# Scheduling changes in the two attention layers: staging slots for the layer-1 value tiles, placement of the probability transposes in the last layer-0 head, and deferral of the layer-1 rotary query work

A Trainium2 kernel in Tile, reviewed for correctness before it was run.

## The reference

~~~python
import math
import jax, jax.numpy as jnp
from jax import lax
import numpy as np
D_MODEL = 1024
BATCH = 1
SEQ = 1024
DEPTH = 2
N_MIXERS = 2
RMS_EPS = 1e-6
ROPE_THETA = 10000.0
Q_BLOCK = 128
MAX_POS_OFFSET = 4096
DA_HEADS = 8
DA_QK_DIM = 64
DA_V_DIM = 2 * DA_QK_DIM
DA_WIDTH = DA_HEADS * DA_V_DIM
MLA_HEADS = 8
MLA_Q_LORA = 384
MLA_KV_LORA = 256
MLA_NOPE = 128
MLA_ROPE = 64
MLA_V = 128
MLA_WIDTH = MLA_HEADS * MLA_V
MLA_IN = MLA_Q_LORA + MLA_KV_LORA + MLA_ROPE + MLA_WIDTH
kernel_name = "hybrid_diffattn_mla_adaln_encoder"
def _rmsnorm(x, g):
    xf = x.astype(jnp.float32)
    y = xf * lax.rsqrt(jnp.mean(xf * xf, axis=-1, keepdims=True) + RMS_EPS)
    return (y * g.astype(jnp.float32)).astype(x.dtype)
def _rope(x, positions):
    d = x.shape[-1]
    half = d // 2
    inv = ROPE_THETA ** (-jnp.arange(half, dtype=jnp.float32) / half)
    ang = positions.astype(jnp.float32)[..., None] * inv
    cos = jnp.cos(ang)[:, :, None, :]
    sin = jnp.sin(ang)[:, :, None, :]
    xf = x.astype(jnp.float32)
    x1, x2 = xf[..., :half], xf[..., half:]
    out = jnp.concatenate([x1 * cos - x2 * sin, x2 * cos + x1 * sin], axis=-1)
    return out.astype(x.dtype)
def _to_blocks(t):
    b, s = t.shape[:2]
    t = t.reshape((b, s // Q_BLOCK, Q_BLOCK) + t.shape[2:])
    return jnp.moveaxis(t, 1, 0)
def _from_blocks(t):
    t = jnp.moveaxis(t, 0, 1)
    return t.reshape((t.shape[0], t.shape[1] * t.shape[2]) + t.shape[3:])
def _lambda_init(layer_idx):
    return 0.8 - 0.6 * math.exp(-0.3 * layer_idx)
def _modulation(c, ada_w, ada_b):
    mod = jax.nn.silu(c) @ ada_w + ada_b
    shift, scale, gate = jnp.split(mod[:, None, :], 3, axis=-1)
    return shift, scale, gate
def _diff_attention(h, positions, w_in, lam_q1, lam_k1, lam_q2, lam_k2, subln_g, w_out, lambda_init):
    b, s, _ = h.shape
    proj = h @ w_in
    q, k, v, z = jnp.split(proj, [DA_WIDTH, 2 * DA_WIDTH, 3 * DA_WIDTH], axis=-1)
    q = _rope(q.reshape(b, s, 2 * DA_HEADS, DA_QK_DIM), positions)
    k = _rope(k.reshape(b, s, 2 * DA_HEADS, DA_QK_DIM), positions)
    q = q.reshape(b, s, DA_HEADS, 2, DA_QK_DIM)
    k = k.reshape(b, s, DA_HEADS, 2, DA_QK_DIM)
    v = v.reshape(b, s, DA_HEADS, DA_V_DIM)
    f32 = jnp.float32
    lam = (jnp.exp(jnp.sum(lam_q1.astype(f32) * lam_k1.astype(f32)))
           - jnp.exp(jnp.sum(lam_q2.astype(f32) * lam_k2.astype(f32))) + lambda_init)
    scale = DA_QK_DIM ** -0.5
    def block(qb):
        sc = jnp.einsum('bqhcd,bkhcd->bhcqk', qb, k, preferred_element_type=f32) * scale
        p = jax.nn.softmax(sc, axis=-1)
        p = p[:, :, 0] - lam * p[:, :, 1]
        return jnp.einsum('bhqk,bkhd->bqhd', p.astype(v.dtype), v)
    o = _from_blocks(lax.map(block, _to_blocks(q)))
    o = _rmsnorm(o, subln_g) * (1.0 - lambda_init)
    o = o.reshape(b, s, DA_WIDTH) * jax.nn.silu(z)
    return o @ w_out
def _mla(h, positions, w_in, q_a_norm_g, w_q_b, kv_a_norm_g, w_kv_b, w_out):
    b, s, _ = h.shape
    proj = h @ w_in
    q_a, c_kv, k_pe, z = jnp.split(
        proj, [MLA_Q_LORA, MLA_Q_LORA + MLA_KV_LORA, MLA_Q_LORA + MLA_KV_LORA + MLA_ROPE], axis=-1)
    q = (_rmsnorm(q_a, q_a_norm_g) @ w_q_b).reshape(b, s, MLA_HEADS, MLA_NOPE + MLA_ROPE)
    q_nope = q[..., :MLA_NOPE]
    q_pe = _rope(q[..., MLA_NOPE:], positions)
    k_pe = _rope(k_pe[:, :, None, :], positions)[:, :, 0]
    kv = (_rmsnorm(c_kv, kv_a_norm_g) @ w_kv_b).reshape(b, s, MLA_HEADS, MLA_NOPE + MLA_V)
    k_nope, v = kv[..., :MLA_NOPE], kv[..., MLA_NOPE:]
    scale = (MLA_NOPE + MLA_ROPE) ** -0.5
    f32 = jnp.float32
    def block(args):
        qn, qp = args
        sc = (jnp.einsum('bqhd,bkhd->bhqk', qn, k_nope, preferred_element_type=f32)
              + jnp.einsum('bqhr,bkr->bhqk', qp, k_pe, preferred_element_type=f32)) * scale
        p = jax.nn.softmax(sc, axis=-1)
        return jnp.einsum('bhqk,bkhd->bqhd', p.astype(v.dtype), v)
    o = _from_blocks(lax.map(block, (_to_blocks(q_nope), _to_blocks(q_pe))))
    o = o.reshape(b, s, MLA_WIDTH) * jax.nn.silu(z)
    return o @ w_out
def setup_inputs(seed: int = 0) -> dict:
    key = jax.random.key(seed)
    ks = jax.random.split(key, 24)
    f32 = jnp.float32
    nrm = lambda k, shape, fan_in: jax.random.normal(k, shape, f32) * (fan_in ** -0.5)
    gain = lambda k, n: 1.0 + 0.02 * jax.random.normal(k, (n,), f32)
    D = D_MODEL
    x = jax.random.normal(ks[0], (BATCH, SEQ, D), f32)
    c = jax.random.normal(ks[1], (BATCH, D), f32)
    offs = jax.random.randint(ks[2], (BATCH, 1), 0, MAX_POS_OFFSET, dtype=jnp.int32)
    positions = offs + jnp.arange(SEQ, dtype=jnp.int32)[None, :]
    return {
        "x": x,
        "c": c,
        "positions": positions,
        "ada_w0": nrm(ks[3], (D, 3 * D), D),
        "ada_b0": 0.02 * jax.random.normal(ks[4], (3 * D,), f32),
        "norm_g0": gain(ks[5], D),
        "w_in0": nrm(ks[6], (D, 4 * DA_WIDTH), D),
        "lam_q1": 0.1 * jax.random.normal(ks[7], (DA_QK_DIM,), f32),
        "lam_k1": 0.1 * jax.random.normal(ks[8], (DA_QK_DIM,), f32),
        "lam_q2": 0.1 * jax.random.normal(ks[9], (DA_QK_DIM,), f32),
        "lam_k2": 0.1 * jax.random.normal(ks[10], (DA_QK_DIM,), f32),
        "subln_g": gain(ks[11], DA_V_DIM),
        "w_out0": nrm(ks[12], (DA_WIDTH, D), DA_WIDTH),
        "ada_w1": nrm(ks[13], (D, 3 * D), D),
        "ada_b1": 0.02 * jax.random.normal(ks[14], (3 * D,), f32),
        "norm_g1": gain(ks[15], D),
        "w_in1": nrm(ks[16], (D, MLA_IN), D),
        "q_a_norm_g": gain(ks[17], MLA_Q_LORA),
        "w_q_b": nrm(ks[18], (MLA_Q_LORA, MLA_HEADS * (MLA_NOPE + MLA_ROPE)), MLA_Q_LORA),
        "kv_a_norm_g": gain(ks[19], MLA_KV_LORA),
        "w_kv_b": nrm(ks[20], (MLA_KV_LORA, MLA_HEADS * (MLA_NOPE + MLA_V)), MLA_KV_LORA),
        "w_out1": nrm(ks[21], (MLA_WIDTH, D), MLA_WIDTH),
        "final_norm_g": gain(ks[22], D),
    }
def reference(x, c, positions,
              ada_w0, ada_b0, norm_g0, w_in0, lam_q1, lam_k1, lam_q2, lam_k2, subln_g, w_out0,
              ada_w1, ada_b1, norm_g1, w_in1, q_a_norm_g, w_q_b, kv_a_norm_g, w_kv_b, w_out1,
              final_norm_g):
    ada_w = (ada_w0, ada_w1)
    ada_b = (ada_b0, ada_b1)
    norm_g = (norm_g0, norm_g1)
    for i in range(DEPTH):
        shift, scale, gate = _modulation(c, ada_w[i], ada_b[i])
        h = _rmsnorm(x, norm_g[i]) * (1.0 + scale) + shift
        if i % N_MIXERS == 0:
            y = _diff_attention(h, positions, w_in0, lam_q1, lam_k1, lam_q2, lam_k2,
                                subln_g, w_out0, _lambda_init(i))
        else:
            y = _mla(h, positions, w_in1, q_a_norm_g, w_q_b, kv_a_norm_g, w_kv_b, w_out1)
        x = x + gate * y
    return _rmsnorm(x, final_norm_g)
_drawn_inputs = setup_inputs
def setup_inputs(seed=0):
    import zlib
    import numpy as np
    out = dict(_drawn_inputs(seed))
    spreads = {}
    factors = {'ada_b0': 2.765,
     'norm_g0': 6.017,
     'lam_q1': 200.0,
     'lam_k1': 64.0,
     'lam_q2': 8.0,
     'lam_k2': 8.0,
     'subln_g': 6.983,
     'ada_b1': 4.924,
     'norm_g1': 8.0,
     'q_a_norm_g': 8.0,
     'kv_a_norm_g': 8.0,
     'final_norm_g': 19.962}
    for name, (base, spread) in spreads.items():
        noise = np.random.default_rng([zlib.crc32(name.encode()), seed]).standard_normal(out[name].shape)
        drawn = base * np.exp(spread * noise) if base else spread * noise
        out[name] = __import__('jax').numpy.asarray(drawn.astype(out[name].dtype))
    for name, factor in factors.items():
        out[name] = (out[name] * factor).astype(out[name].dtype)
    return out
~~~

## The kernel before

This version passed the check below.

Parts that the change does not touch are left out, as marked.

~~~python
import math
from contextlib import ExitStack, nullcontext
import numpy as np
import concourse.bass as bass
import concourse.tile as tile
from concourse import mybir
from concourse._compat import with_exitstack
from concourse.masks import make_identity
F32 = mybir.dt.float32
F32R = mybir.dt.float32r
I32 = mybir.dt.int32
BF16 = mybir.dt.bfloat16
AF = mybir.ActivationFunctionType
ALU = mybir.AluOpType
AX = mybir.AxisListType
PSUM = bass.MemoryType.PSUM
DRAM = bass.MemoryType.DRAM
P = 128
D = 1024
T = 1024
NT = T // P
KT = D // P
HF = 512
NH = 8
QL = 384
KVL = 256
EPS = 1e-6
_W = [("norm_g0", KT), ("ada_bsh0", KT), ("ada_bsc0", KT), ("norm_g1", KT), ("ada_bsh1", KT),
      ("ada_bsc1", KT), ("subln_g", 1), ("q_a_norm_g", 3), ("kv_a_norm_g", 2), ("inv", 1), ("ada_bg0", KT), ("ada_bg1", KT)]
VEC, NVEC = {}, 0
for _n, _c in _W:
    VEC[_n] = (NVEC, _c)
    NVEC += _c
DEF = 7
ROT = 3
FILL0 = ((1, 2, 1, 1, 1, 0), (1, 1, 1, 1, 1, 1)) * 3 + ((1, 2, 1, 1, 1, 0), (1, 1, 1, 1, 1, 0))
FILL1 = ((1, 0, 1, 0), (0, 1, 0, 0)) * 4
SPL1 = 2
Z_PRE = 16
V_LATE = 6
MODS = (2, 2, 2, 2, 0, 0, 0, 0)
MODS_K = 4
V1_AT = (3, 3)
NORM_AT = 5
PRE0 = (0, 0, 0, 0, 1, 2, 2, 3, 2, 2, 2)
PRE1 = (0, 0, 0, 0, 0, 0, 0, 1, 1, 1, 1)
LAST1 = (((0, 1), 0, HF), ((2,), 0, HF), ((3,), 0, 256), ((3,), 256, HF))
Z_LAST = 2
FILL7 = ((0, 1, 2, 1, 1, 0),) + ((0, 1, 1, 1, 1, 0),) * 2
G_WAIT = 5
G1_AT = 7
VB = (3, 3)
WV1 = 3
ADA_B = 4
X1_AT = 6
HL_V = (0, 1)
SKEW1 = 3
X_ACT0 = (0, 2)
X_CUT = 256
WARM = (8, 9)
SIN_AT = (4, 5, 7)
FIN_LAG = 1
SKEW = 1
PADL = 96 // 4
PADR = 96 // 4
GUARD = 2.0 ** 40
FMAX = 3.4028e38
LAM0 = 0.8 - 0.6 * math.exp(-0.3 * 0)
SC0 = 64 ** -0.5
SC1 = 192 ** -0.5
def f32v(ap):
    return ap.bitcast(F32)
@with_exitstack
def trunk(ctx: ExitStack, tc: tile.TileContext, A, out):
    nc = tc.nc
    SP, PE, V, S, G = nc.sync, nc.tensor, nc.vector, nc.scalar, nc.gpsimd
    def pool(stack, name, bufs=1, side="left", space=None):
        kw = dict(name=name, bufs=bufs, reuse_waits="tile")
        if space is not None:
            kw["space"] = space
            if space == DRAM:
# ... lines 82 to 84 left out
        return stack.enter_context(tc.tile_pool(**kw))
# ... lines 86 to 88 left out
    padl.tile([P, PADL], F32, name="padl")
    pst = ExitStack()
    ps = None
    NB = {}
    psa = pool(ctx, "psacc", bufs=1, space=PSUM)
    turn = 0
    def psum(name, **tags):
        nonlocal ps, turn
        pst.close()
        NB.clear()
        NB.update(tags)
        turn = 0
        ps = pool(pst, name, bufs=1, space=PSUM)
    def bank(tag, name, shape=None):
        nonlocal turn
        if tag == "acc":
            turn += 1
            if (turn - 1) % (2 + NB.get("accx", 0)) < 2:
                return psa.tile([P, HF], F32, name=name, tag="acc", bufs=2)
            tag = "accx"
        return ps.tile(shape or [P, HF], F32, name=name, tag=tag, bufs=NB[tag])
    dr = pool(ctx, "dr", bufs=1, space=DRAM)
    padr = pool(ctx, "padr", side="right")
    padr.tile([P, PADR], F32, name="padr")
    wst = pool(ctx, "wst", side="right")
    vS = [[dr.tile([4, 2, P, 2, 4, P], F32, name=f"vS{l}_{f}") for f in range(2)] for l in range(2)]
    oF = [dr.tile([NH, 2, P, HF], F32, name=f"oF{l}") for l in range(2)]
    tS = [dr.tile([7, 4, P, HF], F32, name=f"tS{l}") for l in range(2)]
    sS = [dr.tile([4, 2, P, HF], F32, name=f"sS{l}") for l in range(2)]
    x1S = dr.tile([NT, P, D], F32, name="x1S")
    zS = dr.tile([NH, 2, P, HF], F32, name="zS")
    gateS = [dr.tile([D], F32, name=f"gateS{l}") for l in range(2)]
    ident = const.tile([P, P], F32, name="ident")
    make_identity(nc, ident)
    ones = const.tile([P, P], F32, name="ones")
    V.memset(ones, 1.0)
    cosT = const.tile([P, T], F32, name="cosT")
    sinT = const.tile([P, T], F32, name="sinT")
    vec = const.tile([P, NVEC], F32, name="vec")
# ... lines 128 to 132 left out
    for l in range(2):
        a_ = const.tile([P, KT], F32, name=f"moda{l}")
        b_ = const.tile([P, KT], F32, name=f"modb{l}")
        mods.append((part(f"norm_g{l}"), part(f"ada_bsh{l}"), part(f"ada_bsc{l}"), a_, b_))
    g8 = const.tile([P, 1], F32, name="g8")
    V.tensor_scalar(g8, part("subln_g"), 0.5 * (1.0 - LAM0) * math.sqrt(P) / GUARD, None, op0=ALU.mult)
    qag, kvg, inv = part("q_a_norm_g"), part("kv_a_norm_g"), part("inv")
    neglam = const.tile([P, 1], F32, name="neglam")
    mhalf = const.tile([P, 4], F32, name="mhalf")
    V.memset(mhalf, -0.5)
    def rsqrt(w, n):
        y = sm.tile([P, n], F32, name="rq_y")
# ... lines 145 to 157 left out
    def fetch_strip(srcs, nks):
        raws = []
        for src, nk in zip(srcs, nks):
            raw = wst.tile([P, HF], F32, name="wraw", tag="wraw", bufs=2)
# ... lines 162 to 171 left out
    def split_raw(raw, nk, wp=None, pair_of=None):
# ... lines 173 to 176 left out
        else:
            h_ = (wp or wst).tile([P, HF], F32R, name="wh", tag="whl", bufs=4 if wp else 6)
            l_ = (wp or wst).tile([P, HF], F32R, name="wl", tag="whl", bufs=4 if wp else 6)
        with behind("S"):
            cp = S.copy(h_[:, :n], raw[:, :n])
        sub = (V if pair_of else G).tensor_sub(l_[:, :n], raw[:, :n], f32v(h_[:, :n]))
        if not pair_of:
            in_turn(sub)
        for k in range(nk):
# ... lines 186 to 208 left out
    def gen_strips(items, ready):
        n = len(ready)
        raws = items[n][0]()
        for i, (_, rhs, consume) in enumerate(items):
# ... lines 213 to 215 left out
            for half in range(2):
                for k, _ in enumerate(gen_half(w, rhs, half, lambda acc, half=half, consume=consume: consume(acc, half))):
                    if half == 1 and k in at:
                        for a, b in zip(nxt, split_raw(*raws.pop(0))):
                            a += b
                        if not raws and i + 2 < len(items):
                            raws = items[i + 2][0]()
                            at = at[: at.index(k) + 1]
# ... lines 224 to 248 left out
    def rope(rp, acc, half, scale, eng=G, add=V):
        cs = slice(half * HF, half * HF + HF)
        raw = rp.tile([P, HF], F32, name="rp_raw", tag="rp", bufs=6)
        sw = rp.tile([P, HF], F32, name="rp_sw", tag="rp", bufs=6)
        r = rp.tile([P, HF], F32, name="rp_r", tag="rp", bufs=6)
# ... lines 254 to 260 left out
        if eng is G:
            in_turn(r_)
        def rot():
            in_turn(G.tensor_mul(sw, sw, sinT[:, cs]))
            if add is G:
                in_turn(G.tensor_add(r, r, sw))
        def fin():
            if add is not G:
                with behind("V"):
                    V.tensor_add(r, r, sw)
            return r
        return rot, fin
    def stack_k(t, r):
        with behind("S"):
# ... lines 275 to 287 left out
    def store_v(l, sp, acc, tt, fh, tag="vst", bufs=None):
        v = sp.tile([P, 2, HF], F32R, name="v_hl", tag=tag, bufs=bufs or VB[l])
# ... lines 290 to 296 left out
    def load_v(vp, l, h):
        vt = []
        for th in range(2):
            t = vp.tile([P, 2, 4, P], F32R, name="vt", tag="vt", bufs=3)
            SP.dma_start(f32v(t), vS[l][h // 4][h % 4, th])
            vt.append(t)
        return vt
    def transpose_p(p, pth, ptl, t, kh):
        tr = bank("tr", "tr", [P, 4, P])
# ... lines 306 to 310 left out
        mk["V"] = V.tensor_sub(ptl[kh][:, :, dst], tr, f32v(pth[kh][:, :, dst])).ins
    def pv(o_, vt, pth, ptl, kh):
        for j in range(4):
            mm3(o_, vt[kh][:, 0, j, :], vt[kh][:, 1, j, :], pth[kh][:, j, :], ptl[kh][:, j, :], kh + j == 0, kh * 4 + j == NT - 1)
    def alloc_pt(ap_):
        pth = [ap_.tile([P, 4, 2 * P], F32R, name="pth", tag="pt", bufs=6) for _ in range(2)]
        ptl = [ap_.tile([P, 4, 2 * P], F32R, name="ptl", tag="pt", bufs=6) for _ in range(2)]
        return pth, ptl
    def softmax_part(ap_, s_ps, zs, bufs=3):
        nm = sm.tile([P, 1], F32, name="nm")
        mk["V"] = V.reduce_max(nm, s_ps, axis=AX.X, negate=True).ins
        e = ap_.tile([P, T], F32, name="e", tag="e", bufs=bufs) if ap_ else s_ps
        mk["S"] = S.activation(e, s_ps, AF.Exp, bias=nm, scale=1.0, accum_out=zs).ins
        return e
    def bcast_rows(sp, y, tag, bufs):
        d_ = dr.tile([HF], F32, name="bc_d", tag="bcd", bufs=4)
        SP.dma_start(d_.rearrange("(p t) -> p t", p=P), y)
        b = sp.tile([P, HF], F32, name="bc_s", tag=tag, bufs=bufs)
# ... lines 329 to 332 left out
    def mod_load(src, mp, nb, tag="ada"):
        w = mp.tile([P, D], F32, name="ada", tag=tag, bufs=nb)
# ... lines 335 to 365 left out
    def h_chunk(l, xn4, k, dst, hp, sub=G, wide=False, act=False, f32=None):
# ... lines 367 to 377 left out
        tmp = f32.rearrange("p (j q) -> p j q", j=4) if f32 is not None else hp.tile([P, n, P], F32, name="h32", tag="h32", bufs=2)
# ... lines 379 to 386 left out
    h0 = [[(Hp.tile([P, HF], F32R, name=f"h0h{k}_{f}"), Hp.tile([P, HF], F32R, name=f"h0l{k}_{f}")) for f in range(2)] for k in range(KT)]
# ... lines 388 to 395 left out
    def load_x(half, j):
        if half == 1 and j > 1:
            x_ = [wp.tile([P, HF], F32, name="xth", tag="rp", bufs=6) for _ in range(2)]
        else:
            x_ = [p1.tile([P, D], F32, name="xt", tag="xt", bufs=6)]
# ... lines 401 to 404 left out
    def sq_piece(piece, dst, on_act):
        n = piece.shape[1]
        if on_act:
            junk = p1.tile([P, D], BF16, name="junk", tag="junk", bufs=1)
            return S.activation(junk[:, :n], piece, AF.Square, accum_out=dst)
        junk = p1.tile([P, D], BF16, name="junk2", tag="h32", bufs=2)
        return V.tensor_tensor_reduce(out=junk[:, :n], in0=piece, in1=piece, scale=1.0, scalar=0.0, op0=ALU.mult, op1=ALU.add, accum_out=dst)
    def sq_halves(pieces, dst):
        other = sm.tile([P, 1], F32, name="xs2")
# ... lines 414 to 416 left out
    def fetch_wv(src):
        raw = p1b.tile([P, HF], F32, name="wvr", tag="wvr", bufs=2)
# ... lines 419 to 422 left out
    def split_wv(raw, eng=G):
        h_ = p1b.tile([P, HF], F32R, name="wvh", tag="wv", bufs=16)
        l_ = p1b.tile([P, HF], F32R, name="wvl", tag="wv", bufs=16)
# ... lines 426 to 433 left out
    crow = p1.tile([P, D], F32, name="crow", tag="ada", bufs=ADA_B)
    th = p1.tile([P, D], F32, name="cth", tag="ada", bufs=ADA_B)
# ... lines 436 to 442 left out
    posi = p1.tile([P, 256], I32, name="posi", tag="rot", bufs=3)
    ang = p1.tile([P, 256], F32, name="ang", tag="rot", bufs=3)
    kk = p1.tile([P, 256], F32, name="kk", tag="rot", bufs=3)
    def angles():
# ... lines 447 to 449 left out
        MAGIC = float(1.5 * 2 ** 23)
# ... lines 451 to 453 left out
        PI = float(np.float32(3.1415925))
# ... lines 455 to 472 left out
    c2 = pg.tile([P, D], F32, name="c2")
    y0 = [None] * 4
    ss0 = sm.tile([P, 4], F32, name="xss")
# ... lines 476 to 487 left out
    tabS = [dr.tile([4, 32, 256], F32, name=f"tabS{i}") for i in range(3)]
    nsin = p1.tile([P, 256], F32, name="nsin", tag="rot", bufs=3)
# ... lines 490 to 511 left out
    def ada_pair():
        t = p1.tile([P, 2, HF], F32R, name="wq0", tag="ada", bufs=ADA_B)
# ... lines 514 to 575 left out
    ssa, ssb = [sm.tile([P, 2], F32, name="xss") for _ in range(2)]
# ... lines 577 to 579 left out
    with tc.issue_after(h_chunk.act):
        for j in range(2):
            sx = sm.tile([P, 1], F32, name="xs2")
# ... lines 583 to 621 left out
    KS, QS, GZ = {}, {}, {}
    def k_done(h):
        def f(acc, half):
            rot, fin = rope(wp, acc, half, 1.0, *[G if h else V] * 2)
            def g():
                t = a0a.tile([P, 2, HF], F32R, name="ks", tag="ks", bufs=4)
# ... lines 628 to 630 left out
            sum_ = [lambda: r.append(fin()), None] if h else []
            side.add(*[None] * ROT, rot, *[None] * (DEF - 1 - ROT), *sum_, g)
        return f
    def q_done(h):
        def f(acc, half):
            rot, fin = rope(wp, acc, half, SC0, *[G if h else V] * 2)
            def g():
                qa = a0a.tile([P, 2, HF], F32R, name="qa", tag="qs", bufs=4)
                qb = a0a.tile([P, 2, HF], F32R, name="qb", tag="qs", bufs=4)
# ... lines 640 to 642 left out
            sum_ = [lambda: r.append(fin()), None] if 0 < h < 5 else []
            side.add(*[None] * ROT, rot, *[None] * (DEF - 1 - ROT - (h == NH - 1)), *sum_, g)
        return f
    def silu_gate(tp, acc):
        th = tp.tile([P, HF], F32, name="zth", tag="rp", bufs=6)
        gz = wst.tile([P, HF], F32, name="gz", tag="gz", bufs=3)
# ... lines 649 to 680 left out
    lam4 = p1b.tile([P, 4, 64], F32, name="lam4", tag="lam", bufs=1)
    with tc.issue_after(mod_load.last):
        SP.dma_start(lam4, A["lam"].to_broadcast([P, 4, 64]))
    lp = sm.tile([P, 2], F32, name="lp")
# ... lines 685 to 692 left out
    with tc.issue_after(split_wv.last):
        for t in pend[:4]:
            t()
    turn = 0
    stream0.step(Z_PRE)
    def q_tile(h, half, ti, zz, ep, mid=lambda i: None):
        ql = slice(ti * P, (ti + 1) * P)
        zs = [zz[:, ti : ti + 1], sm.tile([P, 1], F32, name="z1")]
        es = []
        qa, qb = QS[h][half]
        for c in range(2):
            s_ps = bank("sc", "s", [P, T])
            for src, fst in ((qa, True), (qb, False)):
                for kc in range(2):
                    PE.matmul(s_ps[:, kc * HF : (kc + 1) * HF], src[:, c, ql], KS[h][kc][:, c, :], start=fst, stop=not fst)
            with tc.issue_after(combined[-1]) if c == 0 and combined else nullcontext():
                es.append(softmax_part(None if c else ep, s_ps, zs[c], 1 if ep is a0a else 3))
# ... lines 710 to 717 left out
    for tt in range(8):
        if tt == V_LATE:
            psum("ps2", sc=2, tr=1, pv=1)
            zz0 = sm.tile([P, 4], F32, name="zz")
# ... lines 722 to 734 left out
    for n, nb in (("osq", 4), ("o", 2)):
        a0b.tile([P, HF], F32, name=n, tag=n, bufs=nb)
# ... lines 737 to 759 left out
    def subln(o, sq, zz, half, h, dst):
# ... lines 761 to 764 left out
        def rest():
            pt = Y[0] if dst is not None else ssq_at[0] if ssq_at else bank("acc", "ssq")
            for j in range(4):
                PE.matmul(pt[:, j : j + 1], sq[:, j * P : (j + 1) * P], ones[:, 0:1], start=True, stop=True)
            w = sm.tile([P, 4], F32, name="sl_w")
            fin = sm.tile([P, 4], F32, name="sl_f")
            V.tensor_mul(fin, zz, zz)
            V.scalar_tensor_tensor(out=w, in0=fin, scalar=P * EPS / GUARD ** 2, in1=pt[:, 0:4], op0=ALU.mult, op1=ALU.add)
            V.scalar_tensor_tensor(out=fin, in0=fin, scalar=FMAX / GUARD ** 2, in1=w, op0=ALU.mult, op1=ALU.is_ge)
            V.tensor_scalar(w, w, 3.0e38, None, op0=ALU.min)
            y = rsqrt(w, 4)
            in_turn(G.tensor_mul(y, y, fin))
            if dst is not None:
                return lambda: finish(o, y, 0, h, half, dst, None, sq)
            finish(o, y, 0, h, half, None, a0b, sq)
# ... lines 780 to 783 left out
    class Tail:
        def __init__(self, qp, t, e, zz, c):
            self.qp, self.t, self.e, self.zz, self.c = qp, t, e, zz, c
            self.mate = tails[1]
        def turn(self, kh):
            if kh == 0:
                self.pt = alloc_pt(self.c["pool"]) if self.t == 0 else self.mate.pt
                self.mate = None
            transpose_p(self.e, *self.pt, self.t, kh)
        def pv(self, kh):
            c, qp = self.c, self.qp
            if self.t == 0:
                return
            if kh == 0:
                if qp == 0:
                    c["vt"] = c.pop("vt0", None) or load_v(c["pool"], c["l"], c["h"])
                if qp % 2 == 0:
                    c["o_"] = bank("pv", "pv")
                    c["open"](qp // 2)
            cs = slice((qp % 2) * 256, (qp % 2) * 256 + 256)
            pv(c["o_"][:, cs], c["vt"], *self.pt, kh)
            if kh == 1 and qp % 2 == 1:
                c["close"](qp // 2, c["o_"], self.zz)
    tails, hooks = [None, None], []
    def run_tails(fill):
        prev, last = tails
        prev.turn(1)
        fill(0)
        last.turn(0)
        prev.pv(0)
        prev.pv(1)
        fill(1)
        last.turn(1)
        fill(2)
        last.pv(0)
        last.pv(1)
        tails[:] = [None, None]
    def after_scores(fill, n):
        prev, last = tails
        if last:
            last.turn(0)
        fill(n)
        if prev:
# ... lines 827 to 833 left out
            hooks.remove(f)
            f()
    def attn0(h, fills, extra=None, late=None):
        def close(half, o_, zz):
            if late and half == 1:
                ctx_["late"] = late(o_, zz)
                return
            o = a0b.tile([P, HF], F32, name="o", tag="o", bufs=2)
            sq = a0b.tile([P, HF], F32, name="osq", tag="osq", bufs=4)
            head_out(o_, o, sq)
            subln(o, sq, zz, half, h, None)
        ctx_ = dict(pool=a0b, l=0, h=h, open=lambda half: None, close=close)
        for qp in range(4):
            half = qp // 2
            if qp % 2 == 0:
                zz = first.pop(0) if first else sm.tile([P, 4], F32, name="zz")
            for t in range(2):
                fl = fills(qp * 2 + t)
                def fill(i):
                    if fl[i]:
                        stream0.step(fl[i])
                def mid(c):
                    if c == 0:
                        fill(0)
                        if tails[0]:
                            tails[0].turn(1)
                        fill(1)
                if first:
                    e0 = first.pop()
                else:
                    e0 = q_tile(h, half, (qp * 2 + t) % 4, zz, a0b, mid)
                    fill(2)
                    after_scores(fill, 3)
                side.tick()
                tails[:] = [tails[1], Tail(qp, t, e0, zz, ctx_)]
                if extra:
                    extra(qp * 2 + t)
        if late:
            run_tails(lambda i: extra(8 + i))
            while hooks:
                hooks.pop(0)()
            return ctx_["late"]
    def gate_steps0():
        gcol = sm.tile([P, KT], F32, name="gcol", tag="gcol", bufs=1)
        yield
        w = []
        jobs = [mod_job(n) for n in range(sum(MODS) + MODS_K, 2 * KT)]
        late = len(jobs)
        jobs += [(A["ada_g0"][j], part("ada_bg0")[:, j : j + 1], gcol[:, j : j + 1]) for j in range(KT)]
        for n in range(len(jobs)):
# ... lines 884 to 886 left out
            yield
            if n >= late and (n - late) % 2 == 0:
                yield
            with behind("V"):
                mod_dot(w.pop(0), *jobs[n][1:], c2)
                if n == late - 1:
                    g, _, _, a_, _ = mods[1]
                    V.scalar_tensor_tensor(out=a_, in0=a_, scalar=1.0, in1=g, op0=ALU.add, op1=ALU.mult)
# ... lines 895 to 898 left out
        def two(name):
            t = pg.tile([P, D], F32, name=name, tag="ada", bufs=2)
# ... lines 901 to 904 left out
        for h in range(4):
# ... lines 906 to 918 left out
            t2 = a0c.tile([P, HF], F32, name="ot2", tag="ot2", bufs=2)
# ... lines 920 to 959 left out
    class Seven:
# ... lines 961 to 969 left out
        def load(self, home, src):
            ins = SP.dma_start(f32v(home[1]), src)
            self.last = ins.ins
            if mk and not self.l:
                tc.keep_in_program_order(ins)
            return *home, f32v(home[1])
# ... lines 976 to 1005 left out
    class Pre2:
# ... lines 1007 to 1009 left out
        def step(self):
            if not self.n:
                self.accs = [bank("acc", "oy") for _ in range(2)]
            for i in range(2):
                self.sv.mm(0, self.accs[i], self.n, i, start=True)
            self.n += 1
    class Pre7:
        def __init__(self, sv, done):
            self.sv, self.done, self.n = sv, done, 0
        def step(self):
            n, i, h = self.n // 8, self.n // 4 % 2, self.n % 4
            if n and h == 3:
                self.n += 1
                return self.step()
            if not h and not i:
                self.accs = [bank("acc", "oy") for _ in range(2)]
                ssq_at.append(self.accs[1])
# ... lines 1027 to 1033 left out
    def xt2k(name):
        return xp.tile([P, HF], F32R, name=name, tag="x", bufs=16)
    def pair(pl, name):
        return pl.tile([P, HF], F32R, name=name + "h"), pl.tile([P, HF], F32R, name=name + "l")
    k0 = {}
    def home_a0(n):
        if n in (2, 5):
            return [p3.tile([P, HF], F32R, name="oa" + x_, tag="ab", bufs=8) for x_ in "hl"]
        return xt2k("oah"), xt2k("oal")
    def home_w0(n, h):
# ... lines 1044 to 1050 left out
        return [pl.tile([P, HF], F32R, name="wo" + x_, tag=tag, bufs=nb) for x_ in "hl"]
    sv0 = Seven(0, home_a0, home_w0)
    def keep_p1(accs):
        for acc in accs:
            t = wst.tile([P, HF], F32, name="p1", tag="wraw", bufs=2)
# ... lines 1056 to 1061 left out
    def extra0(i):
# ... lines 1063 to 1065 left out
        if i == 1:
            sv0.fetch_w(0, 0)
        if i < Z_LAST:
            return
        sv = sv0
# ... lines 1071 to 1079 left out
        if i == Z_LAST:
# ... lines 1081 to 1086 left out
            k0["o"] = pw.tile([P, HF], F32, name="o7")
            k0["sq"] = wst.tile([P, HF], F32, name="sq7", tag="gz", bufs=3)
            for n in ("11", "21", "12"):
                k0[n] = pw.tile([P, HF], F32, name="k" + n)
# ... lines 1091 to 1115 left out
        if i == 6:
            tc.keep_in_program_order(SP.dma_start(k0["21"], oF[0][3, 1]))
            k0["pair"] = [pw.tile([P, HF], F32, name="ob", tag="ob", bufs=4) for _ in range(4)]
# ... lines 1119 to 1127 left out
    def late0(o_, zz):
# ... lines 1129 to 1141 left out
        return f
    tail0 = attn0(NH - 1, lambda i: FILL7[i] if i <= Z_LAST else (0,) * 6, extra0, late0)
    SP.dma_start(k0["12"], oF[0][NH - 1, 0])
    assert next(gate0, 0) == 0
# ... lines 1146 to 1150 left out
    KP = [kpp.tile([P, HF], F32R, name=f"kps{f}") for f in range(2)]
# ... lines 1152 to 1159 left out
    xf = [(p3x if tt > 3 else p3).tile([P, D], F32, name=f"x0_{tt}") for tt in range(NT)]
    ssa, ssb = [[sm.tile([P, 4], F32, name="ss1") for _ in range(2)] for _ in range(2)]
# ... lines 1162 to 1172 left out
    def add0(tt, acc, f, final=False):
        V.tensor_add(xf[tt][:, halves[f]], xf[tt][:, halves[f]], acc)
        if final:
            SP.dma_start(x1S[tt][:, halves[f]], xf[tt][:, halves[f]])
            junk = p3.tile([P, HF], BF16, name="tjunk", tag="tjunk", bufs=1)
            S.activation(junk, xf[tt][:, halves[f]], AF.Square, accum_out=(ssa, ssb)[f][tt // 4][:, tt % 4 : tt % 4 + 1])
    def group0(gi):
# ... lines 1180 to 1182 left out
        def chunk(k):
# ... lines 1184 to 1186 left out
            else:
                h1[k][0] = [h1p.tile([P, HF], F32R, name="h1_" + x_, tag="h1", bufs=16) for x_ in "hl"]
            lm["V"] = h_chunk(1, fulls, k, h1[k][gi], p3x, V, act=not gi and k in (0, 2), f32=h1f[k] if gi else None)
            if gi == 0:
                lm["h"] = h_chunk.act
# ... lines 1192 to 1209 left out
    Z = pre0.accs
# ... lines 1211 to 1249 left out
    Z = [bank("acc", "oz") for _ in range(2)] + [bank("tr", "oz", [P, HF]) for _ in range(2)]
    for n, rows, acc, f in ((3, 4, Z, 1), (4, 0, Z, 1), (5, 4, Y, 1), (6, 4, Y, 0)):
# ... lines 1252 to 1256 left out
        for i in range(4):
# ... lines 1258 to 1266 left out
            if n == 4:
                SP.dma_start(x1S[i][:, halves[0]], xf[i][:, halves[0]])
                junk = p3.tile([P, HF], BF16, name="tjunk", tag="tjunk", bufs=1)
# ... lines 1270 to 1279 left out
            if i == 1 and n == 5:
                raws = [[], []]
                with tc.issue_after(w6):
                    for k, (tag, nb) in enumerate((("wraw", 2), ("gz", 3))):
                        for f in range(2):
                            raw = wst.tile([P, HF], F32, name="wraw", tag=tag, bufs=nb)
# ... lines 1286 to 1301 left out
    def ut(name, spare=False, dt=F32R):
        return up.tile([P, HF], dt, name=name, tag="us" if spare else "u", bufs=4 if spare else 20)
    TC = {}
    cS = dr.tile([5, 2, 2, P, HF], F32, name="cS")
# ... lines 1306 to 1310 left out
    def rpt(name, dt=F32):
        return wp.tile([P, HF], dt, name=name, tag="rp", bufs=6)
    def kp_half(half, acc):
        rot, fin = rope(wp, acc, half, 1.0)
        def g():
            rot()
            r = fin()
            hi = rpt("kp_h", F32R)
# ... lines 1319 to 1324 left out
    def tmp4(name):
        return p4.tile([P, HF], F32, name=name, tag="zraw", bufs=6)
    def stage(eng):
        return tc.issue_after(lm[eng])
    def combos():
# ... lines 1330 to 1342 left out
        def step(n, k, x, y, dst, y2=None, x2=None):
            t = tmp4(f"t{n}f")
            with stage("V"):
                V.tensor_sub(t, x, y)
                if y2 is not None:
                    V.tensor_sub(t, t, y2)
                if x2 is not None:
                    V.tensor_add(t, t, x2)
            if todo_:
# ... lines 1352 to 1354 left out
        def t4d(k):
            pl, tag = (p4, "t4") if k < 2 else (h1p, "whl")
            return [pl.tile([P, HF], F32R, name="t4" + x_, tag=tag, bufs=4) for x_ in "hl"]
# ... lines 1358 to 1380 left out
    def lora(idx, dst, gvec, width, ws=None, first=None):
# ... lines 1382 to 1384 left out
        def put(i, half, acc):
            t = rpt("craw") if dst and i == 0 else lr.tile([P, HF], F32, name="craw", tag="craw", bufs=7)
            S.copy(t, acc)
            craw[i][half] = t
            if i == 0:
                sums[half] = lr.tile([P, HF], F32, name="csum", tag="csum", bufs=2)
# ... lines 1391 to 1398 left out
        def norm(half):
            pt = bank("tr", "cps", [P, 4, P])
            for j in range(4):
                for t in (sums[half], last[half]):
                    PE.matmul(pt[:, 0, j : j + 1], t[:, j * P : (j + 1) * P], ones[:, 0:1], start=t is sums[half], stop=t is last[half])
            wv = sm.tile([P, 4], F32, name="c_w")
            V.tensor_scalar(wv, pt[:, 0, 0:4], 1.0 / width, EPS, op0=ALU.mult, op1=ALU.add)
            y = rsqrt(wv, 4)
            _, rb = bcast_rows(wp, y, "rp", 6)
# ... lines 1408 to 1413 left out
            def split():
                for i in range(n):
                    t = craw[i][half]
                    hi = p4.tile([P, HF], F32R, name="c_h", tag="zraw", bufs=6)
# ... lines 1418 to 1454 left out
    def z_fetch(p, parts):
        for m, f in parts:
            raw = p4.tile([P, HF], F32, name="zraw", tag="zraw", bufs=6)
# ... lines 1458 to 1460 left out
    for h in range(2):
        w = strip1(6 + h)
        for half in range(2):
            def put(acc, half=half):
                SP.dma_start(zS[h, half], silu_gate(wp, acc))
            half_and_norm(w, half, put)
            if h and not half:
                side.flush()
                z_fetch(1, ((0, 0), (0, 1), (1, 0), (1, 1)))
    assert not norms
    stL.close()
    stv = ExitStack()
    pv1 = pool(stv, "pv1", side="right")
    def z_weights():
        for _ in range(1, NH // 2):
# ... lines 1476 to 1480 left out
            s1 = p4.tile([P, HF], F32, name="zs1", tag="zraw", bufs=6)
# ... lines 1482 to 1487 left out
    def gate_out(h, half, c_, dst):
        th = wst.tile([P, HF], F32, name="zth", tag="gz", bufs=3)
# ... lines 1490 to 1494 left out
    def product(rhs):
# ... lines 1496 to 1500 left out
        return acc
    def z_pair(p, late=lambda i: None):
        more = p + 1 < NH // 2
        u = rpt("zu")
# ... lines 1505 to 1509 left out
        V.tensor_add(u, product(TC[2]), u)
        late(0)
        if more:
            z_fetch(p + 1, ((0, 0), (0, 1)))
        acc = product(TC[3])
        u3 = rpt("zu3")
        V.tensor_add(u3, acc, u)
        late(1)
        acc = product(TC[1])
        c_ = rpt("z22")
        V.tensor_add(c_, acc, u3)
        V.tensor_add(u, acc, u)
        gate_out(2 * p + 1, 1, c_, c_)
        late(2)
        if more:
            z_fetch(p + 1, ((1, 0), (1, 1)))
# ... lines 1526 to 1530 left out
    def load_wk(fh):
        for k in range(2):
            raw = wst.tile([P, HF], F32, name="wvr", tag="wraw", bufs=2)
            SP.dma_start(raw, A["w_v1"][k, fh])
            h_, l_ = [pv1.tile([P, HF], F32R, name="wv" + x_, tag="wv1", bufs=4) if fh else ut("wv" + x_, True) for x_ in "hl"]
            V.tensor_copy(h_, raw)
            (V if fh else G).tensor_sub(l_, raw, f32v(h_))
            wk[k][fh] = (h_, l_)
    def v1_tile(tt, fh, sp, *buf):
        acc = bank("acc", "vps")
        c_ = slice((tt % 4) * P, (tt % 4 + 1) * P)
# ... lines 1542 to 1545 left out
    CK, CQ = [[None, None] for _ in range(2)], [[None, None] for _ in range(3)]
# ... lines 1547 to 1552 left out
    def late_z(i):
        if i == 0:
            load_ck(CK, 3, [(k, half) for half in range(2) for k in range(2)])
            for name, nk in (("w_qr", 3), ("w_kn", 2), ("w_qn", 3)):
                raw = p4.tile([P, HF], F32, name="zraw", tag="zraw", bufs=6)
# ... lines 1558 to 1569 left out
    for tt in range(NT):
        v1_tile(tt, 0, p4, "vst", 6)
    st4.close()
    sth.close()
    cg2 = [ut("c2h", True, F32) for _ in range(2)]
    gw = [ut("gwh", True, F32) for _ in range(2)]
    gcol1 = sm.tile([P, KT], F32, name="gcol", tag="gcol", bufs=1)
    def gate_steps():
# ... lines 1578 to 1604 left out
        for h in range(4):
            (b11, b12), (b21, b22) = b_ = [[ap3.tile([P, HF], F32, name="ob", tag="ob", bufs=nob) for _ in range(2)] for _ in range(2)]
# ... lines 1607 to 1616 left out
            t2 = ap3.tile([P, HF], F32, name="ot2", tag="ob", bufs=nob)
# ... lines 1618 to 1631 left out
    def pair_steps(h, sv=None):
        a = [ap3.tile([P, HF], F32, name="oa", tag="ob", bufs=nob) for _ in range(4)]
# ... lines 1634 to 1649 left out
    st5 = ExitStack()
    ap = pool(st5, "attn1")
    KN, QN, QP, late_q, first_q = {}, {}, {}, [], []
    def kn_done(h):
        def f(acc, half):
            hi, lo = xt2k("kn_h"), xt2k("kn_l")
            S.copy(hi, acc)
            V.tensor_sub(lo, acc, f32v(hi))
            KN.setdefault(h, [None, None])[half] = (hi, lo)
        return f
    def qn_done(h):
        def f(acc, half):
            hi, lo = xt2k("qn_h"), xt2k("qn_l")
            S.mul(hi, acc, SC1)
            V.scalar_tensor_tensor(out=lo, in0=acc, scalar=SC1, in1=f32v(hi), op0=ALU.mult, op1=ALU.subtract)
            QN.setdefault(h, [None, None])[half] = (hi, lo)
        return f
    def qp_done(h):
        def f(acc, half):
            rot, fin = rope(wp, acc, half, SC1, G, G if h or half else V)
            def g():
                qa = ap.tile([P, 2, HF], F32R, name="qpa", tag="qps", bufs=4)
                qb = ap.tile([P, 2, HF], F32R, name="qpb", tag="qps", bufs=4)
                stack_q(qa, qb, fin())
                QP.setdefault(h, [None, None])[half] = qa, qb
            side.add(None, rot, *[None] * (h > 0 and not half))
            if h and half:
                late_q.append(g)
            elif half:
                first_q.append(g)
            else:
                side.add(g)
        return f
    def strip_l1(name, i, nk):
        return lambda: fetch_strip([A[name][i]], [nk])
    items, steps1 = [], []
    for h in range(NH):
        items += [(strip_l1("w_kn", h, 2), CK, kn_done(h)), (strip_l1("w_qn", h, 3), CQ, qn_done(h))]
        if h % 2 == 0:
            items.insert(2 * h + h // 2 + (h > 0), (strip_l1("w_qr", h // 2, 3), CQ, qp_done(h)))
        steps1.append(16 if h % 2 == 0 else 10)
    stream1 = Stream(gen_strips(items, ws1))
    def scores1(h, half, ti, zz):
        c = h % 2
        ql = slice(ti * P, (ti + 1) * P)
        s_ps = bank("sc", "s1", [P, T])
        qh, qlo = QN[h][half]
# ... lines 1697 to 1704 left out
        for i, (lhs, rhs) in enumerate(ops):
            for kc in range(2):
                PE.matmul(s_ps[:, kc * HF : (kc + 1) * HF], lhs, rhs(kc), start=i == 0, stop=i == 4)
            if i == SPL1 and tails[0]:
                tails[0].turn(1)
        return softmax_part(ap, s_ps, zz[:, ti : ti + 1])
    first1 = []
    def attn1(h, fills, extra=None, late=None):
        def open_(half):
            ctx_["gz"] = wst.tile([P, HF], F32, name="gz1", tag="gz", bufs=3)
            SP.dma_start(ctx_["gz"], zS[h, half])
        def close(half, o_, zz):
            if late and half == 1:
                ctx_["late"] = late(o_, zz, ctx_["gz"])
                return
            o = ap2.tile([P, HF], F32, name="o1", tag="o", bufs=2)
            V.scalar_tensor_tensor(out=o, in0=o_, scalar=0.5, in1=ctx_["gz"], op0=ALU.mult, op1=ALU.mult)
            V.reciprocal(zz, zz)
            finish(o, zz, 1, h, half, None, ap2, None)
        ctx_ = dict(pool=ap, l=1, h=h, open=open_, close=close)
        if not h:
            ctx_["vt0"] = vt0
        for qp in range(4):
            half = qp // 2
            if qp % 2 == 0:
                zz = first1.pop(0) if first1 else sm.tile([P, 4], F32, name="zz1")
            for t in range(2):
                ti = (qp * 2 + t) % 4
                fl = fills(qp * 2 + t)
                def fill(i):
                    if fl[i]:
                        stream1.step(fl[i])
                if first1:
                    e = first1.pop()
                else:
                    e = scores1(h, half, ti, zz)
                    fill(0)
                    after_scores(fill, 1)
                tails[:] = [tails[1], Tail(qp, t, e, zz, ctx_)]
                if extra:
                    extra(qp * 2 + t)
        if late:
            run_tails(lambda i: extra(8 + i))
            while hooks:
                hooks.pop(0)()
            return ctx_["late"]
    stream1.step(6)
    v1_left = list(range(NT))
    for n, steps in zip(V1_AT, (steps1[0] - 6, 0)):
        if not steps:
            vt0 = load_v(ap, 1, 0)
        for tt in v1_left[:n]:
            v1_tile(tt, 1, ap, "pt", 6)
        del v1_left[:n]
        stream1.step(steps)
    side.flush()
    psum("ps5", sc=2, tr=1, pv=1)
    zz0 = sm.tile([P, 4], F32, name="zz1")
    first1 += [zz0, scores1(0, 0, 0, zz0)]
    for tt in v1_left:
        v1_tile(tt, 1, ap, "pt", 6)
    stv.close()
    ap2 = pool(st5, "attn1b")
    stp = ExitStack()
    ap3, nob = pool(stp, "attn1c", side="right"), 8
    def amid1(i):
        next(gate1, None)
        if i and first_q:
            first_q.pop()()
    for h in range(NH - 1):
        attn1(h, lambda i: FILL1[i], amid1)
        while late_q:
            late_q.pop(0)()
        stream1.step(sum(steps1[: h + 2]) - stream1.count)
# ... lines 1779 to 1785 left out
    def home_a1(n):
        if n in (2, 3, 6):
            return xt2k("oah"), xt2k("oal")
        return [op.tile([P, HF], F32R, name="oa" + x_, tag="ab", bufs=16) for x_ in "hl"]
    def home_w1(n, h):
        pl, tag, nb = (p6, "wp", 16) if n in (2, 3, 5) else (pw, "wo", 12) if n or h < 2 else (wst, "whl", 6)
        return [pl.tile([P, HF], F32R, name="wo" + x_, tag=tag, bufs=nb) for x_ in "hl"]
    sv = Seven(1, home_a1, home_w1)
    ap3, nob, p6 = pw, 4, None
    o7 = [op.tile([P, HF], F32, name="o17"), op.tile([P, HF], F32, name="dg17")]
    a21_, a11_, a12_ = [op.tile([P, HF], F32, name=f"o1k{i}") for i in range(3)]
# ... lines 1797 to 1855 left out
    xs_ = [p6.tile([P, D], F32, name=f"x1_{tt}") for tt in range(NT)]
    fg = p6.tile([P, D], F32, name="fg")
    held = []
    w_ = [p6.tile([P, 1], F32, name=f"tw{tt}") for tt in range(NT)]
    w4 = p6.tile([P, 4], F32, name="tw")
    y4 = []
    halves = [slice(0, HF), slice(HF, D)]
    def add_to(tt, acc, f, a=0, b=HF, piece=False):
        full = xs_[tt]
        cs = slice(f * HF + a, f * HF + b)
        add = V.tensor_add(full[:, cs], full[:, cs], acc[:, a:b])
        if not piece:
            return add.ins
        early = tt // 4
        ss = sm.tile([P, 1], F32, name="tss")
        junk = p6.tile([P, HF], BF16, name="tjunk", tag="tjunk", bufs=1)
# ... lines 1872 to 1877 left out
        else:
            sums = V.scalar_tensor_tensor(out=w, in0=ss, scalar=1.0 / D, in1=w, op0=ALU.mult, op1=ALU.add).ins
        if not final:
            return add.ins
        if tt == NT - 1:
# ... lines 1883 to 1915 left out
    Y = pre1.accs + [ps.tile([P, HF], F32, name="oy", tag="y", bufs=2) for _ in range(2)]
# ... lines 1917 to 1927 left out
    Z = [bank("z", "oz") for _ in range(4)]
# ... lines 1929 to 1951 left out
    Z = [bank("z", "oz") for _ in range(4)]
# ... lines 1953 to 1980 left out
_ROPE_INV = (10000.0 ** (-np.arange(32) / 32)).astype(np.float32)
def layout(inputs):
    I = {k: np.asarray(v) for k, v in inputs.items()}
    ca = np.ascontiguousarray
    A = {}
# ... lines 1986 to 2019 left out
    small["inv"] = ca(np.tile(_ROPE_INV, 4).reshape(P, 1))
# ... lines 2021 to 2032 left out
def kernel(**inputs):
# ... lines 2034 to 2036 left out
    A = layout(inputs)
    arrays, aps = {}, {}
    for name, a in A.items():
        arrays[f"in_{name}"] = a
        aps[name] = nc.dram_tensor(f"in_{name}", a.shape, mybir.dt.from_np(a.dtype), kind="ExternalInput").ap()
    out = nc.dram_tensor("out_y", (NT, P, D), F32, kind="ExternalOutput").ap()
# ... lines 2043 to 2047 left out
~~~

## The change

The change removes stalls without altering the arithmetic. The first six layer-1 value tiles are staged through the idle "pt", "e" and "vt" slots of the attention pool, so they do not queue for "pt" alone. In the last layer-0 head, once the projection fills have run out, the pending second transpose is issued ahead of the score matmuls. For later layer-1 head pairs, stacking the first half of the rotated query waits one more side tick, so that GpSimd can finish the rotation first.

~~~diff
--- before.py
+++ after.py
@@ -40,8 +40,9 @@
 V_LATE = 6
 MODS = (2, 2, 2, 2, 0, 0, 0, 0)
 MODS_K = 4
 V1_AT = (3, 3)
+V1_HOME = (("pt", 6),) * 3 + (("e", 3),) * 2 + (("vt", 3),)
 NORM_AT = 5
 PRE0 = (0, 0, 0, 0, 1, 2, 2, 3, 2, 2, 2)
 PRE1 = (0, 0, 0, 0, 0, 0, 0, 1, 1, 1, 1)
 LAST1 = (((0, 1), 0, HF), ((2,), 0, HF), ((3,), 0, 256), ((3,), 256, HF))
@@ -851,12 +852,15 @@
                 fl = fills(qp * 2 + t)
                 def fill(i):
                     if fl[i]:
                         stream0.step(fl[i])
+                first_turn = late and qp * 2 + t > Z_LAST
+                if first_turn:
+                    tails[0].turn(1)
                 def mid(c):
                     if c == 0:
                         fill(0)
-                        if tails[0]:
+                        if tails[0] and not first_turn:
                             tails[0].turn(1)
                         fill(1)
                 if first:
                     e0 = first.pop()
@@ -1671,9 +1675,9 @@
                 qa = ap.tile([P, 2, HF], F32R, name="qpa", tag="qps", bufs=4)
                 qb = ap.tile([P, 2, HF], F32R, name="qpb", tag="qps", bufs=4)
                 stack_q(qa, qb, fin())
                 QP.setdefault(h, [None, None])[half] = qa, qb
-            side.add(None, rot, *[None] * (h > 0 and not half))
+            side.add(None, rot, *[None] * (2 * (h > 0 and not half)))
             if h and half:
                 late_q.append(g)
             elif half:
                 first_q.append(g)
@@ -1753,9 +1757,9 @@
     for n, steps in zip(V1_AT, (steps1[0] - 6, 0)):
         if not steps:
             vt0 = load_v(ap, 1, 0)
         for tt in v1_left[:n]:
-            v1_tile(tt, 1, ap, "pt", 6)
+            v1_tile(tt, 1, ap, *V1_HOME[tt])
         del v1_left[:n]
         stream1.step(steps)
     side.flush()
     psum("ps5", sc=2, tr=1, pv=1)
~~~

## The check

The check is the build for the chip, then a run in the instruction-level simulator with its race detector on. The run must end, and the outputs must be finite and agree with the reference within bounds. The ways it can end:

A. it passes
B. a data race: two accesses to the same memory (SBUF, PSUM or DRAM) that nothing orders, a PSUM bank conflict among them
C. a semaphore race: a wait that different increments can meet, or an increment or clear that is not ordered with a wait and can change what the wait sees
D. deadlock or hang: instructions wait on each other for ever, whether the build finds the cycle, the simulator stops, or the run times out
E. NaN or inf turns up in an output or on the way
F. wrong values: finite, but they differ from the reference by more than the check allows
G. a read of memory that was never written or still holds another tile's data, or an access out of bounds
H. the build refuses the kernel: no space, an operand or instruction that the hardware rules do not allow, or a check of the builder such as low-precision accumulation
I. the chip stops the program with an error

## The review, before the run

**Value staging (`V1_HOME`).**
- Sizes match. `v_hl` is [P,2,HF], `pt` is [P,4,2P], `e` is [P,T] and `vt` is [P,2,4,P], all 4 KiB per partition. The buffer counts 6/3/3 equal those of the other users.
- `vt`: `vt0` takes two slots and tile 5 takes the third. Head 1's `load_v` comes after tile 5's store and after head 0's last `pv`.
- `e`: tiles 3 and 4 take two slots and the `first1` scores take the third. The next `e` waits only for an earlier store.
- `pt`: five tiles pass through six slots before `alloc_pt`.
- `vt0` reads `vS[1][0]`, while these tiles write `vS[1][1]`.
- Indices 0..5 fit the six entries. All `ap` tags exist before `ap2` opens. Safe.

**Early transpose (`first_turn`).**
- It applies only with `late` set and trips 3..7, where `tails[0]` always exists. `mid` skips its own call, so each tail still gets `turn(1)` once. `run_tails` serves the last two.
- Its `e` was combined two trips earlier.
- The single `tr` bank sees the same order of transposes.
- The second pair of `pt` slots is freed by `pv(0)`, emitted in the previous trip.
- Tile tracks these operands, so no new race appears, and with the slots freed in that order no new slot cycle either.

**Side queue in `qp_done`: the place that deserves the least trust.**
- `Side` and `Stream` are not shown. The code calls `side.add(None, rot, ...)` and then a separate `side.add(g)`, which is right only if the queue is one FIFO. `attn1` contains no tick, so ticks must come from `stream1.step`. One tick per step fits the constants.
- For h > 0, `add` is G. The `tensor_add(r, r, sw)` is therefore inside `rot`, and `fin` only returns `r`. The half-1 `g` bypasses the queue: `late_q.append(g)`, then `late_q.pop(0)()` right after `attn1`. Nothing checks that `rot` has run.

Steps for the h=2 pair:
- The stream stands at 16 before head 0. Trip 0 there uses `first1` and makes no fills. The other trips of `FILL1` give 10 steps, so head 1 starts at 26.
- The order is kn2 (4 steps, 27–30), qr2 (6 steps, 31–36), then qn2. Half 0 is consumed at step 33 and half 1 at step 36.
- Head 1 makes 12 steps and ends at 38. `late_q` is drained there, before the top-up `stream1.step(42 - 38)`.

Entries that must be popped before the drain:
- Before the change: None, rot, None, g, None, rot, which is six. With a tick after each consume, steps 33..38 give exactly six. A tick before the consume would give five and would already have broken the passing version.
- After the change: None, rot, None, None, g, None, rot, which is seven. Step 37 runs half 0's `g` and step 38 pops None. Half 1's `rot` is still queued when its `g` runs.

`stack_q` then stacks `r` without the sine term. `rot` adds that term during the later top-up, too late for `qa` and `qb`. Tile sees an ordinary read followed by a write, so there is no race. The tiles are written, so there is no NaN and no refused read.

Heads 2 and 3 would use a wrong rotary query for rows 512..1023. The norm gains of 8 on both low-rank paths make the logits large, so the softmax would move far.

The h=4 and h=6 pairs consume half 0 at the fifth of 12 steps, which leaves eight ticks for seven entries. The h=0 pair is covered by `side.flush()`.

**Other.** Delaying half 0's `g` is safe for the four `qps` slots, because the old half-0 tiles are last read in trip 3. Shapes, dtypes and PSUM bank counts are unchanged.

The remaining doubt is a tick hidden in omitted lines, for example in `after_scores`, which would restore the margin.

Chances: A 0.31, B 0.02, C 0.01, D 0.04, E 0.01, F 0.57, G 0.02, H 0.02, I 0.00.

Forecast: F

## The result

The version gave wrong values.

~~~text
output 0 (1, 1024, 1024): relative error 3.333e-01 (under 2e-2 is asked for); farthest at (0, 941, 648): 107.0953369140625 for -69.67343139648438
~~~

## Why

The likely cause is one line in `qp_done`: `side.add(None, rot, *[None] * (2 * (h > 0 and not half)))`. It puts one more placeholder ahead of `rot` for the second half, and that `rot` then misses its deadline.

**Dependency.** For h > 0, `rope` is called with `add` equal to G, so `r` gets its sine part only inside `rot`: `in_turn(G.tensor_mul(sw, sw, sinT[:, cs]))` and then `in_turn(G.tensor_add(r, r, sw))`. `fin` just returns `r`. The second half's `g` is not queued behind its own `rot`. It goes to `late_q.append(g)` and runs at `late_q.pop(0)()` straight after `attn1`. Nothing in the printed lines tests that the queue has reached `rot` by then, so as printed the order of the two rests on the step count.

**The h=2 pair.**
- The stream stands at 16 before head 0. Head 0 takes 10 steps, because its first trip uses `first1` and makes no fills. Head 1 therefore starts at 26.
- `items.insert` places `w_qr` number 1 between kn2 and qn2. Kn2 takes steps 27–30, the rotary strip 31–36. Half 0 is consumed at step 33 and half 1 at step 36.
- `FILL1` gives head 1 twelve steps, so it ends at 38. `late_q` is drained there, before the top-up `stream1.step(sum(steps1[: h + 2]) - stream1.count)`, which is 42 - 38 here.

With one tick per step, steps 33 to 38 pop six entries. Before the change the queue was None, rot, None, g, None, rot: exactly six, with no margin. After it the queue is None, rot, None, None, g, None, rot: seven. The second `rot` is still queued when its `g` runs.

`stack_q` then reads `r` before the sine term is added. The top-up issues the addition afterwards, when `qa` and `qb` are already made. In traced order this is an ordinary read followed by a write, so the dependencies are honoured faithfully in the wrong order. That explains why no race, refused read or NaN appears.

Heads 2 and 3 use this pair, and half 1 covers query rows 512 to 1023. The farthest error is at row 941, inside that range. The value 107.095 for -69.673 is far beyond rounding, as an omitted term in large logits would give. The later pairs escape: for h=4 and h=6 half 0 is consumed at the fifth of twelve steps, leaving eight ticks for seven entries. The h=0 pair is covered by `side.flush()`.

**Repair.** None is shown. The smallest is to restore `*[None] * (h > 0 and not half)`, not run with the other two edits kept. It returns the queue to six entries, which was enough in the version that passed, but the margin stays at zero. A sturdier form, also not run, calls `side.flush()` before the `late_q` loop, so that `rot` would precede its `g`, provided that `flush`, whose body is not printed, runs every queued entry.

By reading, `V1_HOME` and `first_turn` have nothing to do with it. The first changes only which slots of equal size stage the value tiles. The second moves a transpose ahead of score matmuls while each tail still gets each turn once.

**Not settled.** No run isolates the three edits. The class behind `side`, the body of `Stream` and part of `after_scores` are not printed, so one first-in-first-out tick per step is inferred from the constants and from the earlier pass. The tool gives one position only, so confinement to rows 512 to 1023 is not proven, and how it forms 3.333e-01 is not stated.

## On a chip

It would do harm on a chip as well. If the cause is as read, the instructions are emitted in the wrong order, so the engines would stack a query that lacks its sine term, and the result should be finite and wrong, with nothing in this fault that should raise an error. This rests on the kernel's code and the simulator's values; no chip run is shown.

## The review in hindsight

The forecast was right and the cause it named fits the result. The deciding step was to stop at the path that bypasses the queue: "The half-1 `g` bypasses the queue: `late_q.append(g)`, then `late_q.pop(0)()` right after `attn1`. Nothing checks that `rot` has run." It then counted entries against ticks for the first affected pair instead of trusting an added `None`: six before, seven after, six ticks available.

It also used the earlier pass as evidence. A tick before the consume "would give five and would already have broken the passing version", which ruled out five without sight of the queue's class, though not a larger number. Its prediction of rows 512 to 1023 agrees with the reported row 941.

The rate of one tick per step stayed an inference, and the review said so. It also named the omitted lines that could have restored the margin.

## What to carry to other kernels

When a delay is added to a queue of deferred work, look for every consumer that does not go through that queue, and count entries against ticks up to the point where it runs. Do the count for each head or pair, since the first one may have fewer steps than the rest. A framework that derives dependencies from program order cannot object when an update to an already written tile is emitted after the tile's reader; wrong values may then be the only symptom. If the previous version had no spare tick, one more placeholder ahead of the producer is enough to break it, and an explicit flush or a check is safer than a count.
